# Transformer block: two feed-forward layers around a gated delta-rule token mixer

A Trainium2 kernel in Tile, and a series of changes to it. Each change is traced through the code, then its result is given.

The kernel runs a feed-forward layer, a mixer and a second feed-forward layer on feature-major activations, with every projection done as three matmuls over a high and low float32r split. `Stream` loads and splits weight units in the order of the spec lists, and `block` multiplies each unit by three column chunks into `ps` tiles that the following `flush` evacuates. Work around the matmuls is written as Python generators on named lanes; `tick`, `drain` and `drain_all` step them against a modelled time `pet`, which fixes the order in which instructions are written. The mixer computes keys, queries, values and gates, inverts triangular blocks in `solve_gen`, runs the chunk recurrence in `scan_gen` and forms its output in `o_gen`, with intermediates kept in DRAM. Tile orders the instructions and hands out the slots of pools such as `rows` (21), `smalls` (7) and `psum` (8).

## The inputs

The reference program's inputs, by name, type and shape:

~~~text
x_prompt: float32 [1, 1024, 1024]
x_sample: float32 [8, 4, 1024]
state_conv: float32 [1, 8, 3, 3072]
state_ssm: float32 [1, 8, 8, 128, 128]
ffn1_w_up: float32 [1, 1024, 5632]
ffn1_w_down: float32 [1, 2816, 1024]
ln1_g: float32 [1, 1024]
ln1_b: float32 [1, 1024]
w_in: float32 [1, 1024, 8208]
b_in: float32 [1, 8208]
gm_v_g: float32 [1, 1024]
gm_v_b: float32 [1, 1024]
gm_w_s: float32 [1, 8, 128, 128]
gm_b_s: float32 [1, 8, 128]
dn_conv_w: float32 [1, 4, 3072]
dn_a_log: float32 [1, 8]
dn_dt_bias: float32 [1, 8]
dn_norm_w: float32 [1, 128]
w_branch_a: float32 [1, 1024, 1024]
w_branch_b: float32 [1, 1024, 1024]
w_out: float32 [1, 1024, 1024]
ln2_g: float32 [1, 1024]
ln2_b: float32 [1, 1024]
ffn2_w_up: float32 [1, 1024, 5632]
ffn2_w_down: float32 [1, 2816, 1024]
ln3_g: float32 [1, 1024]
ln3_b: float32 [1, 1024]
~~~

## The kernel

This version passes the check below. Parts that the changes do not touch are left out, as marked.

~~~python
import math
from collections import deque
from contextlib import ExitStack
import numpy as np
import concourse.bacc as bacc
import concourse.bass as bass
import concourse.tile as tile
from concourse import mybir
from concourse.bass_utils import run_bass_kernel_spmd
F32 = mybir.dt.float32
F32R = mybir.dt.float32r
I32 = mybir.dt.int32
AF = mybir.ActivationFunctionType
ALU = mybir.AluOpType
AX = mybir.AxisListType
PSUM = bass.MemoryType.PSUM
DRAM = bass.MemoryType.DRAM
P = 128
NT = 1056
NP = 1024
C = 352
NC = 3
KT = 8
NFF = 22
NH = 8
NCH = 8
ALPHA = 2.0 ** 0.25
NROWS = 21
NSMALL = 7
GC = math.sqrt(2.0 / math.pi)
GA = 4
CI, CU, CO, CM1, CM2, CU4, CO4, CM1S, CM2S, CBM = 0, 128, 256, 384, 512, 640, 672, 704, 736, 768
CW = 776
UK, UQ, UV, UU, UGA, UGB, UZ = 0, 8, 16, 24, 32, 40, 48
PLN = 0
PB = 48
PCW = PB + 64
PNW = PCW + 96
PW = PNW + 1
RBD, RAL, RDT, RGG, RGB, RBS = 0, 16, 24, 32, 1056, 2080
RWID = 3104
# ... lines 42 to 59 left out
def units(w):
    n = w.shape[1] // P
    return np.ascontiguousarray(w.reshape(KT, P, n, P).transpose(2, 1, 0, 3))
def fm(v):
    return np.ascontiguousarray(v.reshape(-1, P).T)
def pack(inp):
# ... lines 66 to 73 left out
    b = a["b_in"][0]
    o = {"u": 0, "gv": 1024, "q": 2048, "k": 3072, "v": 4096, "z": 5120, "bd": 6144, "ga": 6160, "gb": 7184}
    order = ["k", "q", "v", "u", "ga", "gb", "z", "gv"]
    d["wm"] = units(np.concatenate([w[:, o[n]:o[n] + 1024] for n in order], 1))
# ... lines 78 to 98 left out
OUTS = {
# ... lines 100 to 113 left out
    def __init__(self, k, eng, fixed, rate):
        self.k, self.eng, self.fixed, self.rate = k, eng, fixed, rate
        self.end = 0.0
    def cost(self, name, kw):
        x = kw.get("in_") if name in ("tensor_reduce", "bn_stats") else kw.get("out")
        n = 1
        for d in x.shape[1:]:
            n *= d
        r = self.rate / 2 if name in ("tensor_scalar", "tensor_copy", "memset") and self.rate < 1.5 and self.rate > 1 else self.rate
        return self.fixed + n * r / 1000
    def __getattr__(self, name):
        f = getattr(self.eng, name)
        def call(*a, **kw):
            k = self.k
            c = self.cost(name, kw if "out" in kw or "in_" in kw else {"out": a[0]})
            self.end = max(self.end, k.cur) + c
            k.cur = self.end
            return f(*a, **kw)
        return call
class Core:
    def __init__(self, k, nc):
        self.tensor, self.sync = nc.tensor, nc.sync
        self.vector = Engine(k, nc.vector, 0.10, 1.04)
        self.scalar = Engine(k, nc.scalar, 0.19, 0.72)
        self.gpsimd = Engine(k, nc.gpsimd, 0.12, 2.2)
class Act:
    def __init__(self, k, name):
        self.k, self.name = k, name
        self.t = {}
    def drop(self):
        self.t = {}
    def tile(self, nm, c):
        if (nm, c) not in self.t:
            self.k.n += 1
            self.t[nm, c] = self.k.acts.tile([P, KT * C], F32R, name=f"{self.name}{nm}{c}_{self.k.n}", tag="act")
        return self.t[nm, c]
    def hi(self, k, c, n=1):
        return self.tile("h", c)[:, k * C:(k + n) * C]
    def lo(self, k, c, n=1):
        return self.tile("l", c)[:, k * C:(k + n) * C]
class Stream:
    def __init__(self, k, specs):
        self.k, self.specs = k, specs
        self.raw, self.parts = {}, {}
        self.nd = self.ns = 0
    def load_to(self, n):
        while self.nd < min(n, len(self.specs)):
            ap, w, _ = self.specs[self.nd]
            t = self.k.row(f"w{self.nd}", F32, w)
            self.k.nc.sync.dma_start(t, ap)
            self.raw[self.nd] = t
            self.nd += 1
    def split_to(self, n):
        k, nc = self.k, self.k.nc
        while self.ns < min(n, len(self.specs)):
            i = self.ns
            self.load_to(i + 1)
            k.cur = k.pet
            _, w, sc = self.specs[i]
            raw = self.raw.pop(i)
            hi = k.row(f"wh{i}", F32R, w)
            lo = k.row(f"wl{i}", F32R, w)
            if sc == 1.0:
                nc.scalar.copy(hi, raw)
                k.tt(lo, raw, hi.bitcast(F32), ALU.subtract, 2.0)
            else:
                nc.scalar.activation(hi, raw, AF.Copy, scale=sc)
# ... lines 181 to 183 left out
    def get(self, i):
        self.split_to(i + 1)
        return self.parts[i]
class Kern:
    def __init__(self, nc, tc, I, O, scratch=None):
        self.cur = 0.0
        self.nc, self.tc, self.I, self.O = Core(self, nc), tc, I, O
        self.dbg = scratch or {}
        self.pend = []
        self.lanes = {}
        self.pet = 0.0
        self.ssum = {}
        self.gdone, self.solved, self.combed, self.kdone, self.qdone = False, False, 0, 0, 0
        self.sct, self.scw, self.scn, self.vdone, self.zdone, self.odone, self.omm = {}, {}, {}, 0, 0, 0, 0
        self.n = 0
    def row(self, name, dt=F32, w=NT):
        self.n += 1
        return self.rows.tile([P, w], dt, name=f"{name}_{self.n}", tag="row")
    def small(self, name, w=C, dt=F32):
        self.n += 1
        return self.smalls.tile([P, w], dt, name=f"{name}_{self.n}", tag="sm")
    def tiny(self, name, w):
        self.n += 1
        return self.tinies.tile([P, w], F32, name=f"{name}_{self.n}", tag="ty")
    def big(self, name, w=4 * NT):
        self.n += 1
        return self.bigs.tile([P, w], F32, name=f"{name}_{self.n}", tag="big")
    def ps(self, name="ps"):
        self.n += 1
        return self.psum.tile([P, 512], F32, name=f"{name}_{self.n}", tag="ps")
    def scr(self, name, shape):
        if name in self.dbg:
            return self.O[name]
        return self.dram.tile(list(shape), F32, name="scr_" + name)
    def const(self, name, shape, dt=F32):
        return self.consts.tile(list(shape), dt, name=name)
    def tt(self, out, in0, in1, op, slack=0.4):
        v, g = self.nc.vector, self.nc.gpsimd
        n = 1
        for d in out.shape[1:]:
            n *= d
        tv, tg = max(v.end, self.cur) + 0.1 + n * 1.04e-3, max(g.end, self.cur) + 0.12 + n * 2.2e-3
        (g if tg < tv + slack else v).tensor_tensor(out=out, in0=in0, in1=in1, op=op)
    def flush(self):
        p, self.pend = self.pend, []
        for f in p:
            self.cur = self.pet
            f()
    def add_bg(self, g, lane=None, delay=0.0):
        if lane is None:
            self.n += 1
            lane = f"lane{self.n}"
        self.lanes.setdefault(lane, deque()).append([g, self.pet + delay])
        return g
    def later(self, delay, f):
        def g():
            f()
            return
            yield
        self.add_bg(g(), None, delay)
    def step(self, lane):
# ... lines 245 to 249 left out
        try:
            d = next(e[0])
            e[1] = max(self.cur, self.pet) + (0.3 if d is None else d)
        except StopIteration:
            q.popleft()
            if q:
                q[0][1] = max(q[0][1], self.pet)
            else:
                del self.lanes[lane]
    def tick(self):
        for lane in list(self.lanes):
            if lane in self.lanes:
                self.step(lane)
    def drain(self, g):
        while True:
            q = [q for q in self.lanes.values() if any(g is e[0] for e in q)]
            if not q:
                return
            self.pet = max(self.pet, q[0][0][1])
            self.tick()
    def drain_all(self):
        while self.lanes:
            self.pet = max(self.pet, min(q[0][1] for q in self.lanes.values()))
            self.tick()
    def piece(self, mm, evac):
        mm()
        self.flush()
        if evac is not None:
            self.pend.append(evac)
    def pe(self, n, t):
        self.pet += n * t
        self.cur = max(self.cur, self.pet)
    def mm3(self, ps, ui_lhs, rhs, ks, m=P):
        nc = self.nc
        n = len(ks)
        for i, kk in enumerate(ks):
            lh, ll = ui_lhs(kk)
            xh, xl = rhs(kk)
            nc.tensor.matmul(ps[:m, :C], lh, xh, start=(i == 0), stop=False)
            nc.tensor.matmul(ps[:m, :C], lh, xl, start=False, stop=False)
            nc.tensor.matmul(ps[:m, :C], ll, xh, start=False, stop=(i == n - 1))
            self.pe(3, 0.149)
            if i % 2:
                self.flush()
                self.tick()
    def unit_piece(self, ui, X, c, evac, m=P):
        hi, lo = self.st.get(ui)
        w = hi.shape[1] // KT
        ps = self.ps()
        def mm():
            self.mm3(ps, lambda k: (hi[:, k * w:(k + 1) * w], lo[:, k * w:(k + 1) * w]),
                     lambda k: (X.hi(k, c), X.lo(k, c)), range(KT), m)
        self.piece(mm, lambda: evac(ps))
    def rsqrt(self, y, x, t):
        nc = self.nc
        nc.vector.tensor_scalar(out=t.bitcast(I32), in0=x.bitcast(I32), scalar1=1, scalar2=None, op0=ALU.logical_shift_right)
        nc.vector.tensor_scalar(out=y.bitcast(I32), in0=t.bitcast(I32), scalar1=-1, scalar2=0x5F3759DF, op0=ALU.mult, op1=ALU.add)
        for _ in range(3):
            nc.vector.tensor_tensor(out=t, in0=y, in1=y, op=ALU.mult)
            nc.vector.scalar_tensor_tensor(out=t, in0=t, scalar=-0.5, in1=x, op0=ALU.mult, op1=ALU.mult)
            nc.vector.scalar_tensor_tensor(out=y, in0=t, scalar=1.5, in1=y, op0=ALU.add, op1=ALU.mult)
    def accv(self, f, c):
        return self.acc[f // 4][:, (f % 4) * NT + c * C:(f % 4) * NT + (c + 1) * C]
    def acc4(self, h, c):
        return self.acc[h].rearrange("p (k n) -> p k n", k=4)[:, :, c * C:(c + 1) * C]
    def sum_step(self, f, c):
        nc = self.nc
        if f == 0:
            return
        if f == 1:
            self.ssum[c] = self.small(f"ss{c}")
            self.tt(self.ssum[c], self.accv(0, c), self.accv(1, c), ALU.add)
        else:
            self.tt(self.ssum[c], self.ssum[c], self.accv(f, c), ALU.add)
    def ln_gen(self, c, which, emit):
        nc = self.nc
# ... lines 326 to 329 left out
        yield
        sq = []
        for h in range(2):
            a = self.acc4(h, c)
            v.scalar_tensor_tensor(out=a, in0=mu[:, :C].unsqueeze(1).to_broadcast([P, 4, C]), scalar=-1.0 / 1024, in1=a,
                                   op0=ALU.mult, op1=ALU.add)
            for i in range(2):
                sq.append(self.row("lsq", F32, 2 * C).rearrange("p (k n) -> p k n", k=2))
                nc.scalar.activation(sq[-1], a[:, 2 * i:2 * i + 2], AF.Square)
        yield -0.5
        s2 = self.small("s2")
# ... lines 341 to 370 left out
    def split_to(self, t):
        hi, lo, x = t
        self.nc.scalar.copy(hi, x)
        self.tt(lo, x, hi.bitcast(F32), ALU.subtract)
    def split_x(self, X, f, c, x32):
        self.nc.scalar.copy(X.hi(f, c), x32)
        self.tt(X.lo(f, c), x32, X.hi(f, c).bitcast(F32), ALU.subtract)
    DOWNS = [(2 * g, 2 * g + 1) for g in range(9)] + [(18,), (19, 20, 21)]
    def ffn_specs(self, i):
        out = []
        def up(j):
            for kind, o in (("a", 0), ("g", NFF)):
                out.append((self.I[f"wu{i}"][o + j].rearrange("p k c -> p (k c)"), 1024, 1.0, (kind, j)))
# ... lines 384 to 390 left out
    def ffn(self, base, X, wait, last):
# ... lines 392 to 399 left out
        H = {}
# ... lines 401 to 404 left out
            def ev_a(ps):
                hold["a"] = ps
# ... lines 407 to 420 left out
            def mm():
                self.mm3(ps, lambda j: (w[j][0][:, f * P:(f + 1) * P], w[j][1][:, f * P:(f + 1) * P]),
                         lambda j: (H[j][0][:, c * C:(c + 1) * C], H[j][1][:, c * C:(c + 1) * C]), js)
            def ev():
                a = self.accv(f, c)
                nc.vector.scalar_tensor_tensor(out=a, in0=ps[:, :C], scalar=0.25, in1=a, op0=ALU.mult, op1=ALU.add)
                if fin:
                    self.sum_step(f, c)
# ... lines 429 to 464 left out
        for c in range(NC):
            for f in range(KT):
                down(dj, f, c, True)
                if c == 1 and f == 0:
                    st.load_to(at["d", dj[-1]] + 3)
            self.pend.append(lambda c=c: last(c))
        return at["d", 21] + 1
    def mix_specs(self):
        I = self.I
        out = [(I["wbd"].rearrange("p k c -> p (k c)"), 128, 1.0, ("bd", 0))]
        def wm(kind, u0, j):
            out.append((I["wm"][u0 + j].rearrange("p k c -> p (k c)"), 1024, 1.0, (kind, j)))
        for kind, u0, js in (("k", 0, range(8)), ("q", 8, range(8)), ("v", 16, range(8)), ("z", 48, range(8)),
                             ("ga", 32, range(GA)), ("gv", 56, range(8)), ("ga", 32, range(GA, 8)), ("u", 24, range(8)),
                             ("gb", 40, range(8))):
            for j in js:
                wm(kind, u0, j)
        for kind, n in (("wba", "pa"), ("wbb", "pb")):
            for j in range(8):
                out.append((I[kind][j].rearrange("p k c -> p (k c)"), 1024, 1.0, (n, j)))
        for c in range(NC):
            for j in range(8):
                out.append((I["wo"][j].rearrange("p k c -> p (k c)"), 1024, 0.5, ("o", c * 8 + j)))
        return out
    def block(self, keys, X, evac, major=False, wait=None, done=None, start=None):
        st, at = self.st, self.at
        if major:
            st.split_to(at[keys[0]] + 2)
            for c in range(NC):
                if wait:
                    wait(c)
                for i, key in enumerate(keys):
                    if c == 0:
                        st.split_to(at[key] + 2)
                        st.load_to(at[key] + 4)
                        if start:
                            start(key)
                    self.unit_piece(at[key], X, c, lambda ps, key=key, c=c: evac(key, c, ps), 16 if key[0] == "bd" else P)
                if done:
                    self.pend.append(lambda c=c: done(c))
        else:
            for key in keys:
                st.split_to(at[key] + 1)
                st.load_to(at[key] + 3)
                if start:
                    start(key)
                for c in range(NC):
                    self.unit_piece(at[key], X, c, lambda ps, key=key, c=c: evac(key, c, ps))
                    if c == 0:
                        st.split_to(at[key] + 2)
                        st.load_to(at[key] + 4)
    def bias(self, u):
        return self.prm[:, PB + u:PB + u + 1]
# ... lines 518 to 530 left out
        def t3(name):
            return self.tiny(name, 72).rearrange("p (n x) -> p n x", x=8)
# ... lines 533 to 600 left out
    def conv_start(self, un):
# ... lines 602 to 604 left out
        sx = self.tinies.tile([P, 56], F32, name=f"sx{un}_{self.n}", tag="sx", bufs=6).rearrange("p (b x) -> p b x", x=7)
# ... lines 606 to 609 left out
    def conv_evac(self, pc, un, c, ps):
        a, b = self.nc.scalar.activation, self.bias(un)
        pc, sx = pc
        if c < 2:
            a(pc[:, c * C:(c + 1) * C], ps[:, 0:C], AF.Identity, bias=b)
        else:
            a(pc[:, 2 * C:NP], ps[:, 0:320], AF.Identity, bias=b)
            a(sx[:, :, 3:7], ps[:, 320:352].rearrange("p (b t) -> p b t", t=4), AF.Identity, bias=b)
# ... lines 618 to 636 left out
    def tr8(self, src):
        nc = self.nc
        pa, pb = self.ps("ta"), self.ps("tb")
        for n in range(8):
            nc.tensor.transpose((pa, pb)[n // 4][:, (n % 4) * P:(n % 4 + 1) * P], src[:, n * P:(n + 1) * P], self.ident)
        self.pe(8, 0.107)
        return pa, pb
    def mm8(self, lhs, rhs):
        nc = self.nc
        pa, pb = self.ps("ma"), self.ps("mb")
        for n in range(8):
            nc.tensor.matmul((pa, pb)[n // 4][:, (n % 4) * P:(n % 4 + 1) * P], lhs[:, n * P:(n + 1) * P], rhs[:, n * P:(n + 1) * P],
                             start=True, stop=True)
        self.pe(8, 0.218)
        return pa, pb
    def halves(self, x):
        return x[:, 0:512], x[:, 512:1024]
    def v3(self, x):
        return x.rearrange("p (n j) -> p n j", j=P)
    def bc(self, col, n0=0, n=8):
        return col[:, n0:n0 + n].unsqueeze(2).to_broadcast([P, n, P])
    def sumsq(self, pa, pb, ss, h):
        for n in range(8):
            j = self.small("sj", P)
            self.nc.scalar.activation(j, (pa, pb)[n // 4][:, (n % 4) * P:(n % 4 + 1) * P], AF.Square, accum_out=ss[:, h, n:n + 1])
    def k_gen(self, h, pc):
# ... lines 663 to 667 left out
        A = [hb[:, i * 1024:(i + 1) * 1024] for i in range(4)]
# ... lines 669 to 734 left out
    def rsi_gen(self):
# ... lines 736 to 741 left out
        v.scalar_tensor_tensor(out=self.rsi.rearrange("p h n -> p (h n)"), in0=x, scalar=0.5, in1=y, op0=ALU.mult, op1=ALU.mult)
        while self.qdone < 8:
            yield 1.0
        v.tensor_scalar(out=self.ssq, in0=self.ssq, scalar1=4e-6, scalar2=1.28e-4, op0=ALU.add, op1=ALU.mult)
    def v_gen(self, h, pc):
# ... lines 747 to 752 left out
        yield
        vt = self.row("vt", F32, 1024)
        for i, x in enumerate((pa, pb)):
            nc.vector.tensor_tensor(out=self.v3(self.halves(vt)[i]), in0=self.v3(x), in1=self.bc(self.rsi[:, h, :], 4 * i, 4), op=ALU.mult)
        yield
        nc.sync.dma_start(self.scvt[:, :, h, :].rearrange("n p j -> p n j"), self.v3(vt))
        self.vdone += 1
    def solve_gen(self):
        nc = self.nc
        v = nc.vector
        while self.kdone < 8:
            yield 1.0
        yield 4.0
        Ab, Tb = self.big("sA", 4096), self.big("sT", 4096)
        for h in range(8):
            for s in range(2):
                p0 = h * 16 + s * 8
                nc.sync.dma_start(Ab[p0:p0 + 8, :].rearrange("n (i j) -> n i j", j=64),
                                  self.scN[h, s * 64:(s + 1) * 64, :, s * 64:(s + 1) * 64].rearrange("i n j -> n i j"))
        nc.gpsimd.memset(Tb, 0.0)
        nc.gpsimd.memset(Tb[:, 0:4096:65], 1.0)
        A, T = Ab.rearrange("p (i j) -> p i j", j=64), Tb.rearrange("p (c j) -> p c j", j=64)
        yield 8.0
        cost = 0.0
        m0, m1 = self.row("sP", F32, 1024), self.row("sQ", F32, 1024)
        def prod(e, i, c0, o, m):
            n, w = min(16, i - c0), i - c0
            x = m[:, o:o + n * w].rearrange("p (c j) -> p c j", j=w)
            e.tensor_tensor(out=x, in0=T[:, c0:c0 + n, c0:i], in1=A[:, i, c0:i].unsqueeze(1).to_broadcast([P, n, w]), op=ALU.mult)
            return c0, n, x
        def fold(i, c0, n, x):
            v.tensor_reduce(out=T[:, c0:c0 + n, i:i + 1].rearrange("p c j -> p (c j)"), in_=x, axis=AX.X, op=ALU.add)
        for i in range(1, 64):
            b1 = prod(nc.gpsimd if i > 32 else v, i, 16, 0, m1) if i > 16 else None
            b0 = prod(v, i, 0, 0, m0)
            if v.end > self.pet + 1.5:
                yield -1.0
            fold(i, *b0)
            late = [prod(v, i, c0, o, m0) for c0, o in ((32, 0), (48, 512)) if i > c0]
            if late and v.end > self.pet + 1.5:
                yield -1.0
            for b in late:
                fold(i, *b)
            if b1:
                fold(i, *b1)
            if v.end > self.pet + 1.5:
                yield -1.0
        for s in range(4):
            nc.scalar.copy(A[:, s * 16:(s + 1) * 16, :], T[:, :, s * 16:(s + 1) * 16].rearrange("p c j -> p j c"))
            yield
        nc.sync.dma_start(self.scT, Tb)
        nc.sync.dma_start(self.scTn, Ab)
        self.solved = True
    def comb_gen(self, h):
        nc = self.nc
        while not self.solved:
            yield 1.0
        tt = self.row(f"tt{h}", F32, 1024)
        t3 = self.v3(tt)
        b4 = self.scT.rearrange("(h s n) (j i) -> h s j n i", s=2, n=8, i=64)
        bn = self.scTn.rearrange("(h s n) (j i) -> h s j n i", s=2, n=8, i=64)
        for s in range(2):
            nc.sync.dma_start(t3[s * 64:(s + 1) * 64, :, s * 64:(s + 1) * 64], b4[h, s])
        nc.gpsimd.memset(t3[64:128, :, 0:64], 0.0)
        tn = self.row(f"tn{h}", F32, 1024)
        nc.sync.dma_start(tn[0:64, 0:512].rearrange("p (n j) -> p n j", j=64), bn[h, 0])
# ... lines 819 to 835 left out
        nc.scalar.copy(t3[0:64, :, 64:128], px[0:64].rearrange("p (n j) -> p n j", j=64))
        yield
        nc.vector.tensor_tensor(out=t3, in0=t3, in1=self.bc(self.brk[:, h, :]), op=ALU.mult)
        yield
        nc.sync.dma_start(self.sctt[:, :, h, :].rearrange("n p j -> p n j"), t3)
        self.combed += 1
    def scan_load(self, c):
        nc = self.nc
        b = self.big(f"sc{c}", 4096)
        t = [b[:, i * 1024:(i + 1) * 1024] for i in range(4)]
        for i in (2, 0, 1, 3):
            nc.sync.dma_start(t[i], (self.scvt, self.sctt, self.sckp, self.sckt)[i][c].rearrange("p h j -> p (h j)"))
        self.sct[c] = t
    def mm4(self, lhs, rhs, g):
        nc = self.nc
        ps = self.ps("ma")
        for i in range(4):
            h = slice((4 * g + i) * P, (4 * g + i + 1) * P)
            nc.tensor.matmul(ps[:, i * P:(i + 1) * P], lhs[:, h], rhs[:, h], start=True, stop=True)
        self.pe(4, 0.218)
        return ps
    def scan_gen(self, g):
        nc = self.nc
        v = nc.vector
        sl = slice(g * 512, (g + 1) * 512)
        S = None
        while self.combed < 8:
            yield 1.0
        yield 5.0 * g
        for c in range(8):
            while c not in self.sct:
                yield 0.5
            vt, tt, kp, kt = self.sct[c]
            if c:
                x = self.mm4(kp, S, g)
                yield
                r = vt[:, sl]
                v.scalar_tensor_tensor(out=r, in0=x, scalar=-1.0, in1=r, op0=ALU.mult, op1=ALU.add)
                yield
            x = self.mm4(tt, vt, g)
            yield
            while self.omm < c:
                yield 0.3
            if c not in self.scw:
                self.scw[c] = [self.row(n, F32, 1024) for n in ("W", "S", "sq", "sk")]
                for y, n in zip(self.scw[c][2:], (self.scqp, self.scqk)):
                    nc.sync.dma_start(y, n[c].rearrange("p h j -> p (h j)"))
            W, S2, qp, qk = self.scw[c]
            eT = self.eTot.rearrange("p (h n) -> p h n", h=8)[:, 4 * g:4 * g + 4, c]
            if c:
                t = self.cur
                nc.gpsimd.tensor_tensor(out=self.v3(S2[:, sl]), in0=self.v3(S[:, sl]), in1=self.bc(eT, 0, 4), op=ALU.mult)
                self.cur = t
            nc.scalar.copy(W[:, sl], x)
            yield
            x = self.mm4(kt, W, g)
            yield
            if c:
                v.tensor_tensor(out=S2[:, sl], in0=x, in1=S2[:, sl], op=ALU.add)
            else:
                v.tensor_copy(S2[:, sl], x)
            self.scn[c] = self.scn.get(c, 0) + 1
            if self.scn[c] == 2:
                self.add_bg(self.o_gen(c, qp, qk, S, W), f"o{c % 2}")
                if c < 6:
                    self.scan_load(c + 2)
            S = S2
            yield
        nc.sync.dma_start(self.O["sp"].rearrange("p h j -> p (h j)")[:, sl], S[:, sl])
    def o_gen(self, c, qp, qk, S, W):
        nc = self.nc
        po = self.ps("oa"), self.ps("ob")
        for h in range(8):
            o = po[h // 4][:, (h % 4) * P:(h % 4 + 1) * P]
            sl = slice(h * P, (h + 1) * P)
            if c:
                nc.tensor.matmul(o, qp[:, sl], S[:, sl], start=True, stop=False)
            nc.tensor.matmul(o, qk[:, sl], W[:, sl], start=(c == 0), stop=True)
            if h % 2:
                self.pe(4, 0.218)
                if h == 7:
                    self.omm += 1
                yield 0.0
        z = self.row("zr", F32, 1024)
        nc.sync.dma_start(self.v3(z), self.scz[:, :, c * P:(c + 1) * P].rearrange("h p t -> p h t"))
        on = self.row("on", F32, 1024)
        yield from self.o_norm(po, P, on, self.ssq[:, :, c])
        yield
        pt = self.ps("pt"), self.ps("pt")
        for h in range(8):
            nc.tensor.transpose(pt[h // 4][:, (h % 4) * P:(h % 4 + 1) * P], on[:, h * P:(h + 1) * P], self.ident)
        self.pe(8, 0.107)
        yield
        for i, x in enumerate(pt):
            zz = self.halves(z)[i]
            nc.vector.scalar_tensor_tensor(out=zz, in0=x, scalar=self.nwh, in1=zz, op0=ALU.mult, op1=ALU.mult)
        yield
        nc.sync.dma_start(self.scyb[:, :, c * P:(c + 1) * P].rearrange("h p t -> p h t"), self.v3(z))
        self.odone += 1
    def o_norm(self, po, m, on, eq):
        nc = self.nc
        v = nc.vector
        nb = len(po)
        nh = nb * 4
        ms, x, y, t = self.tiny("ms", nh), self.tiny("ox", nh), self.tiny("oy", nh), self.tiny("ot", nh)
        for i in range(nh):
            j = self.small("sj", P)
            nc.scalar.activation(j[0:m], po[i // 4][0:m, (i % 4) * P:(i % 4 + 1) * P], AF.Square, accum_out=ms[0:m, i:i + 1])
        yield
        v.scalar_tensor_tensor(out=x[0:m], in0=ms[0:m], scalar=1.0 / 128, in1=eq[0:m], op0=ALU.mult, op1=ALU.add)
        self.rsqrt(y[0:m], x[0:m], t[0:m])
        for i in range(nb):
            v.tensor_tensor(out=self.v3(on)[0:m, 4 * i:4 * i + 4], in0=self.v3(po[i])[0:m], in1=self.bc(y, 4 * i, 4)[0:m], op=ALU.mult)
    def sample_gen(self, i):
        nc = self.nc
        v = nc.vector
        mm, tr, ident = nc.tensor.matmul, nc.tensor.transpose, self.ident
        hs = slice(4 * i, 4 * i + 4)
        while self.vdone < 8:
            yield 1.0
        S0 = []
# ... lines 957 to 963 left out
        D = self.row("Ds", F32, 896)
        nc.sync.dma_start(D[0:32, 768:896], self.scGs[hs, :].rearrange("h j -> (h j)").partition_broadcast(32))
        yield 4.0
        kv = self.row("kv", F32, 1024)
        kt, vt = self.halves(kv)
        sq = self.row("ssq", F32, 512)
        for g, (dst, off) in enumerate(((kt, 0), (None, 32), (vt, 64))):
            pt = self.ps("st")
            for h in range(4):
# ... lines 973 to 975 left out
            if g < 2:
                nc.scalar.activation(sq[0:32], pt[0:32], AF.Square)
            if g != 1:
                nc.scalar.copy(dst[0:32], pt[0:32])
# ... lines 980 to 999 left out
        def mask(o):
            return self.cst[0:32, o:o + 32].unsqueeze(1).to_broadcast(m4)
# ... lines 1002 to 1045 left out
        Z = [self.row("Z", F32, 1024), self.row("Z", F32, 1024)]
# ... lines 1047 to 1074 left out
        W = kS[0:32, 0:512]
# ... lines 1076 to 1117 left out
    def biased(self, ps, b):
        x, s = self.small("gx"), self.small("gq")
        self.nc.scalar.activation(x, ps[:, 0:C], AF.Identity, bias=b)
        self.nc.scalar.activation(s, x, AF.Square, scale=math.sqrt(0.044715))
        return x, s
    def gelu2(self, x, s, out=None):
        nc = self.nc
        nc.vector.scalar_tensor_tensor(out=s, in0=s, scalar=1.0, in1=x, op0=ALU.add, op1=ALU.mult)
        yield
        nc.scalar.activation(s, s, AF.Tanh, scale=GC)
        yield
        nc.vector.scalar_tensor_tensor(out=s if out is None else out, in0=s, scalar=1.0, in1=x, op0=ALU.add, op1=ALU.mult)
# ... lines 1130 to 1202 left out
    def mixer(self, base, X, wait, last, x1s):
# ... lines 1204 to 1229 left out
        self.scks = sc("ks", (P, 8, 96))
        self.scz, self.scyb = sc("z", (8, P, NT)), sc("yb", (8, P, NT))
        scg = {n: sc(n, (8, P, NT)) for n in ("ga", "gb")}
        scya = sc("ya", (NC, P, KT, C))
        bdf = self.row("bdf")
        pcs = {}
        gts, hold, gens, mx, vtm = {}, {}, {}, {}, {}
        def start(key):
            kind, h = key
            if kind in "kqv":
                pcs[key] = self.conv_start({"k": 0, "q": 8, "v": 16}[kind] + h)
        def evac(key, c, ps):
            kind, h = key
            if kind == "bd":
                nc.scalar.activation(bdf[0:16, c * C:(c + 1) * C], ps[0:16, 0:C], AF.Identity, bias=bbd)
                if c == 2:
                    self.add_bg(self.bd_gen(bdf), "bd", 0.6)
                return
            un = {"k": 0, "q": 8, "v": 16}[kind] + h
            self.conv_evac(pcs[key], un, c, ps)
            if c == 2:
                pc = pcs.pop(key)
                f = {"k": self.k_gen, "q": self.q_gen, "v": self.v_gen}[kind]
                gens[key] = self.add_bg(f(h, pc), f"{kind}{h % 2}", 0.8)
        kqv = [(n, h) for n in "kqv" for h in range(8)]
        self.block([("bd", 0)] + kqv[:3], X, evac, major=True, wait=wait, start=start)
        gens["rsi"] = self.add_bg(self.rsi_gen())
        gens["solve"] = self.add_bg(self.solve_gen(), "delta")
        self.block(kqv[3:], X, evac, start=start)
        def z_gen(j, c, z, t):
            v.scalar_tensor_tensor(out=z, in0=t, scalar=1.0, in1=z, op0=ALU.add, op1=ALU.mult)
            yield
            nc.sync.dma_start(self.scz[j, :, c * C:(c + 1) * C], z)
            self.zdone += 1
        def evac_z(key, c, ps):
            j = key[1]
            z, t = self.small("z"), self.small("tz")
            nc.scalar.activation(z, ps[:, 0:C], AF.Identity, bias=self.bias(UZ + j))
            nc.scalar.activation(t, ps[:, 0:C], AF.Tanh, scale=0.5, bias=hbias[:, 16 + j:17 + j])
            self.add_bg(z_gen(j, c, z, t), None, 0.8)
        def g_gen(dst, t):
            nc.gpsimd.tensor_scalar(out=t, in0=t, scalar1=1.0, scalar2=None, op0=ALU.add)
            yield
            nc.sync.dma_start(dst, t)
        def evac_g(key, c, ps):
            kind, j = key
            t = self.small("tg")
            i = (0 if kind == "ga" else 8) + j
            nc.scalar.activation(t, ps[:, 0:C], AF.Tanh, scale=0.5, bias=hbias[:, i:i + 1])
            self.add_bg(g_gen(scg[kind][j, :, c * C:(c + 1) * C], t), None, 0.8)
        sg = [self.add_bg(self.sample_gen(i), "samp") for i in range(2)]
        self.block([("z", j) for j in range(8)], X, evac_z)
        self.block([("ga", j) for j in range(GA)], X, evac_g)
        self.flush()
        self.drain(sg[1])
        cb = [self.add_bg(self.comb_gen(h), "comb") for h in range(8)]
        def gt_gen(j, c, x, t):
            yield from self.gelu2(x, t, gts[j][:, c * C:(c + 1) * C])
            gts["n", j] = gts.get(("n", j), 0) + 1
        def evac_gv(key, c, ps):
            kind, j = key
            if c == 0:
                gts[j] = self.row(f"gt{j}")
            self.add_bg(gt_gen(j, c, *self.biased(ps, self.bias(56 + j))), None, 1.0)
            if c == 2:
                if not vtm:
                    vtm.update({n: self.row(f"vtm{n}", F32, 1024) for n in range(9)})
                gens["gv", j] = self.add_bg(self.gv_gen(j, gts, vtm), "gv", 1.0)
        self.block([("gv", j) for j in range(8)], X, evac_gv)
        gens["ln"] = self.add_bg(self.gvln_gen(vtm, hold))
        def gv_done():
            hold["vtm"] = 1
            return
            yield
        self.flush()
        self.add_bg(gv_done(), "gv")
        self.block([("ga", j) for j in range(GA, 8)], X, evac_g)
        self.flush()
        self.drain(gens["solve"])
        self.drain(gens["ln"])
        self.drain(cb[7])
        def u_gen(j, c, x, u):
            yield from self.gelu2(x, u)
            while hold["mixed"] <= j:
                yield 0.5
            v.scalar_tensor_tensor(out=u, in0=mx[j][:, c * C:(c + 1) * C], scalar=0.5, in1=u, op0=ALU.mult, op1=ALU.mult)
            yield
            nc.sync.dma_start(scya[c, :, j, :], u)
        def evac_u(key, c, ps):
            self.add_bg(u_gen(key[1], c, *self.biased(ps, self.bias(UU + key[1]))), None, 1.0)
        hold["mixed"] = 0
        def mix(j):
            if j < 8:
                mx[j] = self.row(f"mx{j}")
                gens["x", j] = self.add_bg(self.mix_gen(j, vtm, hold, mx[j]), "mix")
        def start_u(key):
            mix(key[1] + 1)
        mix(0)
        self.scan_load(0)
        self.scan_load(1)
        self.block([("u", j) for j in range(8)], X, evac_u, start=start_u)
        self.flush()
        self.drain_all()
        for g in range(2):
            self.add_bg(self.scan_gen(g), f"scan{g}")
        def load_split(Y, src, c):
            for k in range(0, KT, 3):
                n = min(3, KT - k)
                x = self.row("yr")[:, 0:n * C]
                nc.sync.dma_start(x.rearrange("p (k n) -> p k n", k=n), src(c, k, n))
                yield 3.5
                self.split_to((Y.hi(k, c, n), Y.lo(k, c, n), x))
                yield -1.0
        YB, YA = Act(self, "yb"), Act(self, "ya")
        def done_g(c):
            gens["a", c] = self.add_bg(load_split(YA, lambda c, k, n: scya[c, :, k:k + n, :], c))
        self.block([("gb", j) for j in range(5)], X, evac_g)
        self.block([("gb", j) for j in range(5, 8)], X, evac_g, major=True, done=done_g)
        X.drop()
        M = []
        tg = {}
        scpa = sc("pa", (8, P, NT))
        def mv(f, c):
            return M[f // 4][:, (f % 4) * NT + c * C:(f % 4) * NT + (c + 1) * C]
        def start_p(key):
            kind, j = key
            if kind == "pb":
                tg[key] = [self.row(f"{n}{j}") for n in ("ga", "gb", "pa")]
                for x, n in zip(tg[key], (scg["ga"], scg["gb"], scpa)):
                    nc.sync.dma_start(x, n[j])
                self.later(4.0, lambda: gate(key))
        def gate(key):
            if len(tg[key]) == 3:
                ga, pa = tg[key][0], tg[key].pop()
                self.tt(ga, ga, pa, ALU.mult, 4.0)
        def evac_p(key, c, ps):
            kind, j = key
            sl = slice(c * C, (c + 1) * C)
            if kind == "pa":
                t = self.small("pa")
                nc.scalar.copy(t, ps[:, 0:C])
                self.later(0.8, lambda: nc.sync.dma_start(scpa[j][:, sl], t))
                return
            gate(key)
            ga, gb = tg[key]
            v.tensor_tensor(out=gb[:, sl], in0=ps[:, 0:C], in1=gb[:, sl], op=ALU.mult)
            self.tt(mv(j, c), gb[:, sl], ga[:, sl], ALU.add, 1.0)
        def done_a(c):
            gens["b", c] = self.add_bg(load_split(YB, lambda c, k, n: self.scyb[k:k + n, :, c * C:(c + 1) * C].rearrange("k p n -> p k n"), c))
        def wait_of(k):
            def w(c):
                self.flush()
                if (k, c) not in gens:
                    return
                self.drain(gens[k, c])
            return w
        pb, pa = [("pb", j) for j in range(8)], [("pa", j) for j in range(8)]
        self.block(pa[:3], YA, evac_p, major=True, wait=wait_of("a"), start=start_p)
        self.block(pa[3:5], YA, evac_p, start=start_p)
        self.flush()
        self.drain_all()
# ... lines 1391 to 1393 left out
        MM = Act(self, "mm")
# ... lines 1395 to 1404 left out
        def done_b(c):
            gens["m", c] = self.add_bg(m_gen(c), None, 1.0)
        self.block(pb[:3], YB, evac_p, major=True, wait=wait_of("b"), start=start_p)
        self.block(pb[3:5], YB, evac_p, start=start_p)
        self.block(pb[5:], YB, evac_p, major=True, done=done_b, start=start_p)
# ... lines 1410 to 1418 left out
                def evac_o(ps, f=f, c=c):
                    a = self.accv(f, c)
                    v.tensor_tensor(out=a, in0=a, in1=ps[:, 0:C], op=ALU.add)
                    self.sum_step(f, c)
# ... lines 1423 to 1425 left out
    def build(self, ctx, upto="all"):
# ... lines 1427 to 1429 left out
        self.consts = e(tc.tile_pool(name="consts", bufs=1))
        self.rows = e(tc.tile_pool(name="rows", bufs=NROWS))
        self.bigs = e(tc.tile_pool(name="bigs", bufs=2))
        self.acts = e(tc.tile_pool(name="acts", bufs=6))
        self.smalls = e(tc.tile_pool(name="smalls", bufs=NSMALL))
        self.tinies = e(tc.tile_pool(name="tinies", bufs=11))
        self.psum = e(tc.tile_pool(name="psum", bufs=8, space=PSUM))
        self.dram = e(tc.tile_pool(name="dram", bufs=1, space=DRAM))
# ... lines 1438 to 1450 left out
        X = Act(self, "x")
# ... lines 1452 to 1461 left out
        def wait_x(c):
            for g in range(4):
                lo, hi = (t.rearrange("p (k n) -> p k n", k=2) for t in (X.lo(2 * g, c, 2), X.hi(2 * g, c, 2)))
                x = self.acc4(g // 2, c)[:, g % 2 * 2:g % 2 * 2 + 2]
                nc.scalar.copy(hi, x)
                nc.vector.tensor_tensor(out=lo, in0=x, in1=hi.bitcast(F32), op=ALU.subtract)
                nc.gpsimd.tensor_scalar(out=x, in0=x, scalar1=ALPHA, scalar2=None, op0=ALU.mult)
        gens = {}
        def waiter(w):
            def f(c):
                self.flush()
                self.drain(gens[w, c])
            return f
        def laster(w, emit):
            def f(c):
                gens[w, c] = self.add_bg(self.ln_gen(c, w, emit), None, 1.0)
            return f
        X1, X2 = Act(self, "x1"), Act(self, "x2")
        x1s = self.scr("x1", (NC, P, KT, C))
        def norm_x(X, s, f, c, z, g, b):
            if s == 0:
                nc.scalar.activation(X.hi(f, c), z, AF.Identity, scale=g, bias=b)
                nc.vector.tensor_scalar(out=z, in0=z, scalar1=g, scalar2=b, op0=ALU.mult, op1=ALU.add)
            else:
                self.tt(X.lo(f, c), z, X.hi(f, c).bitcast(F32), ALU.subtract)
        def emit1(s, f, c, z, g, b):
            norm_x(X1, s, f, c, z, g, b)
            if s and f % 4 == 3:
                nc.sync.dma_start(x1s[c, :, f - 3:f + 1, :], self.acc4(f // 4, c))
        def emit2(s, f, c, z, g, b):
            norm_x(X2, s, f, c, z, g, b)
            if s:
                nc.scalar.activation(z, z, AF.Copy, scale=ALPHA)
        def emit3(s, f, c, z, g, b):
            if s:
                y = self.small("y")
                nc.scalar.activation(y, z, AF.Identity, scale=g, bias=b)
                nc.sync.dma_start(O["y"][f, :, c * C:(c + 1) * C], y)
# ... lines 1500 to 1513 left out
def make(nc, ins, outs, upto="all", scratch=None):
    I = {n: nc.dram_tensor("in_" + n, a.shape, mybir.dt.from_np(a.dtype), kind="ExternalInput").ap() for n, a in ins.items()}
    O = {n: nc.dram_tensor("out_" + n, s, F32, kind="ExternalOutput").ap() for n, s in outs.items()}
    with tile.TileContext(nc) as tc, ExitStack() as ctx:
        Kern(nc, tc, I, O, scratch).build(ctx, upto)
def kernel(**inputs):
    ins = pack(inputs)
    nc = bacc.Bacc("TRN2", target_bir_lowering=False, num_devices=1)
    make(nc, ins, OUTS)
    r = run_bass_kernel_spmd(nc, [{"in_" + n: a for n, a in ins.items()}], core_ids=[0])
    return unpack({n: r.results[0]["out_" + n] for n in OUTS})
~~~

## The check

Each version is built for the chip and then run in the instruction-level simulator with its race detector on. The run must end, and the outputs must be finite and agree with the reference within bounds. A version can fail by a data race (a PSUM bank conflict among them), a semaphore race, a deadlock, NaN or inf, wrong values, a read of memory that it has not written, or a refusal by the build. The simulator fills memory that was never written with NaN and refuses most reads of bytes that still belong to an earlier tile. Tile gives a tile its slot at its first write; tiles of one tag take their slots in the order in which the code first writes them, while other ready work may be reordered; a deadlock over slots is found when the kernel is built.

## Change 1, to the kernel above

This one passes the check and is taken as given; a later change starts from it.

~~~diff
--- before.py
+++ after.py
@@ -28,7 +28,7 @@
 NROWS = 21
 NSMALL = 7
 GC = math.sqrt(2.0 / math.pi)
-GA = 4
+GA, GB = 6, 3
 CI, CU, CO, CM1, CM2, CU4, CO4, CM1S, CM2S, CBM = 0, 128, 256, 384, 512, 640, 672, 704, 736, 768
 CW = 776
 UK, UQ, UV, UU, UGA, UGB, UZ = 0, 8, 16, 24, 32, 40, 48
@@ -291,7 +291,7 @@
             self.pe(3, 0.149)
             if i % 2:
                 self.flush()
-                self.tick()
+            self.tick()
     def unit_piece(self, ui, X, c, evac, m=P):
         hi, lo = self.st.get(ui)
         w = hi.shape[1] // KT
@@ -475,8 +475,8 @@
         def wm(kind, u0, j):
             out.append((I["wm"][u0 + j].rearrange("p k c -> p (k c)"), 1024, 1.0, (kind, j)))
         for kind, u0, js in (("k", 0, range(8)), ("q", 8, range(8)), ("v", 16, range(8)), ("z", 48, range(8)),
-                             ("ga", 32, range(GA)), ("gv", 56, range(8)), ("ga", 32, range(GA, 8)), ("u", 24, range(8)),
-                             ("gb", 40, range(8))):
+                             ("ga", 32, range(GA)), ("gv", 56, range(8)), ("ga", 32, range(GA, 8)), ("gb", 40, range(GB)), ("u", 24, range(8)),
+                             ("gb", 40, range(GB, 8))):
             for j in js:
                 wm(kind, u0, j)
         for kind, n in (("wba", "pa"), ("wbb", "pb")):
@@ -782,14 +782,18 @@
             return c0, n, x
         def fold(i, c0, n, x):
             v.tensor_reduce(out=T[:, c0:c0 + n, i:i + 1].rearrange("p c j -> p (c j)"), in_=x, axis=AX.X, op=ALU.add)
+        def ahead():
+            return v.end > self.pet + 0.8
         for i in range(1, 64):
             b1 = prod(nc.gpsimd if i > 32 else v, i, 16, 0, m1) if i > 16 else None
             b0 = prod(v, i, 0, 0, m0)
-            if v.end > self.pet + 1.5:
+            while ahead():
                 yield -1.0
             fold(i, *b0)
+            while ahead():
+                yield -1.0
             late = [prod(v, i, c0, o, m0) for c0, o in ((32, 0), (48, 512)) if i > c0]
-            if late and v.end > self.pet + 1.5:
+            while ahead():
                 yield -1.0
             for b in late:
                 fold(i, *b)
@@ -842,9 +846,9 @@
     def scan_load(self, c):
         nc = self.nc
         b = self.big(f"sc{c}", 4096)
-        t = [b[:, i * 1024:(i + 1) * 1024] for i in range(4)]
-        for i in (2, 0, 1, 3):
-            nc.sync.dma_start(t[i], (self.scvt, self.sctt, self.sckp, self.sckt)[i][c].rearrange("p h j -> p (h j)"))
+        t = [b[:, i * 1024:(i + 1) * 1024] for i in range(4)] + [self.row(f"sq{c}", F32, 1024), self.row(f"sk{c}", F32, 1024)]
+        for x, s in zip(t[2:3] + t[:2] + t[3:], (self.sckp, self.scvt, self.sctt, self.sckt, self.scqp, self.scqk)):
+            nc.sync.dma_start(x, s[c].rearrange("p h j -> p (h j)"))
         self.sct[c] = t
     def mm4(self, lhs, rhs, g):
         nc = self.nc
@@ -861,11 +865,14 @@
         S = None
         while self.combed < 8:
             yield 1.0
-        yield 5.0 * g
+        if not self.sct:
+            self.scan_load(0)
+            self.scan_load(1)
+        yield 6.0 + 5.0 * g
         for c in range(8):
             while c not in self.sct:
                 yield 0.5
-            vt, tt, kp, kt = self.sct[c]
+            vt, tt, kp, kt, qp, qk = self.sct[c]
             if c:
                 x = self.mm4(kp, S, g)
                 yield
@@ -1303,7 +1310,7 @@
             yield
         self.flush()
         self.add_bg(gv_done(), "gv")
-        self.block([("ga", j) for j in range(GA, 8)], X, evac_g)
+        self.block([("ga", j) for j in range(GA, 8)] + [("gb", j) for j in range(GB)], X, evac_g)
         self.flush()
         self.drain(gens["solve"])
         self.drain(gens["ln"])
@@ -1343,7 +1350,7 @@
         YB, YA = Act(self, "yb"), Act(self, "ya")
         def done_g(c):
             gens["a", c] = self.add_bg(load_split(YA, lambda c, k, n: scya[c, :, k:k + n, :], c))
-        self.block([("gb", j) for j in range(5)], X, evac_g)
+        self.block([("gb", j) for j in range(GB, 5)], X, evac_g)
         self.block([("gb", j) for j in range(5, 8)], X, evac_g, major=True, done=done_g)
         X.drop()
         M = []
~~~

## Change 2, on top of change 1

This one passes the check and is taken as given; a later change starts from it.

~~~diff
--- before.py
+++ after.py
@@ -797,9 +797,11 @@
                 yield -1.0
             for b in late:
                 fold(i, *b)
+            while ahead():
+                yield -1.0
             if b1:
                 fold(i, *b1)
-            if v.end > self.pet + 1.5:
+            while ahead():
                 yield -1.0
         for s in range(4):
             nc.scalar.copy(A[:, s * 16:(s + 1) * 16, :], T[:, :, s * 16:(s + 1) * 16].rearrange("p c j -> p j c"))
@@ -846,9 +848,9 @@
     def scan_load(self, c):
         nc = self.nc
         b = self.big(f"sc{c}", 4096)
-        t = [b[:, i * 1024:(i + 1) * 1024] for i in range(4)] + [self.row(f"sq{c}", F32, 1024), self.row(f"sk{c}", F32, 1024)]
-        for x, s in zip(t[2:3] + t[:2] + t[3:], (self.sckp, self.scvt, self.sctt, self.sckt, self.scqp, self.scqk)):
-            nc.sync.dma_start(x, s[c].rearrange("p h j -> p (h j)"))
+        t = [b[:, i * 1024:(i + 1) * 1024] for i in range(4)]
+        for i in (2, 0, 1, 3):
+            nc.sync.dma_start(t[i], (self.scvt, self.sctt, self.sckp, self.sckt)[i][c].rearrange("p h j -> p (h j)"))
         self.sct[c] = t
     def mm4(self, lhs, rhs, g):
         nc = self.nc
@@ -865,14 +867,11 @@
         S = None
         while self.combed < 8:
             yield 1.0
-        if not self.sct:
-            self.scan_load(0)
-            self.scan_load(1)
-        yield 6.0 + 5.0 * g
+        yield 5.0 * g
         for c in range(8):
             while c not in self.sct:
                 yield 0.5
-            vt, tt, kp, kt, qp, qk = self.sct[c]
+            vt, tt, kp, kt = self.sct[c]
             if c:
                 x = self.mm4(kp, S, g)
                 yield
~~~

## Change 3, to the kernel above

~~~diff
--- before.py
+++ after.py
@@ -896,7 +896,7 @@
                 v.tensor_copy(S2[:, sl], x)
             self.scn[c] = self.scn.get(c, 0) + 1
             if self.scn[c] == 2:
-                self.add_bg(self.o_gen(c, qp, qk, S, W), f"o{c % 2}")
+                self.add_bg(self.o_gen(c, qp, qk, S, W), "o")
                 if c < 6:
                     self.scan_load(c + 2)
             S = S2
@@ -904,6 +904,8 @@
         nc.sync.dma_start(self.O["sp"].rearrange("p h j -> p (h j)")[:, sl], S[:, sl])
     def o_gen(self, c, qp, qk, S, W):
         nc = self.nc
+        z = self.row("zr", F32, 1024)
+        nc.sync.dma_start(self.v3(z), self.scz[:, :, c * P:(c + 1) * P].rearrange("h p t -> p h t"))
         po = self.ps("oa"), self.ps("ob")
         for h in range(8):
             o = po[h // 4][:, (h % 4) * P:(h % 4 + 1) * P]
~~~

The change puts all `o_gen` generators on one lane, `"o"`, and adds a `zr` row and its load from `scz` at the head of `o_gen`. Two things are to be checked: whether the added `zr` row leaves enough `row` slots for the tiles written before its release, and whether `omm` still reaches `c` for each `scan_gen` wait with the `o_gen` calls serialized.

`o_gen` now opens with a `zr` row and its load, but the old pair after the matmul loop still stands and rebinds `z`. The first row's only access is its own load from `scz`, whose stores were all written before `scan_gen` was added. It is freed when that load lands and needs nothing later. Two lanes could hold two `zr` and two `on` rows, four in all; one lane holds at most two `zr` and one `on`, three. The 21 slots meet no higher demand from `o_gen`.

At chunk c a `scan_gen` waits for `self.omm` to reach c, before it takes the rows of `self.scw[c]`, so only one chunk's `W`, `sq` and `sk` rows can await their output matmuls. That wait needs the `o_gen` calls of chunks 0 to c - 1, each queued once `scn` reaches 2. Neither `o_gen` nor `o_norm` has a wait loop, so each lane head runs to its end and the next follows. Eight calls give eight increments, and the largest wait is 7.

Verdict: it passes the check.

Result: the version passed the check.

## Change 4, on top of change 2

~~~diff
--- before.py
+++ after.py
@@ -1309,7 +1309,7 @@
             yield
         self.flush()
         self.add_bg(gv_done(), "gv")
-        self.block([("ga", j) for j in range(GA, 8)] + [("gb", j) for j in range(GB)], X, evac_g)
+        self.block([("ga", j) for j in range(GA, 8)], X, evac_g)
         self.flush()
         self.drain(gens["solve"])
         self.drain(gens["ln"])
~~~

The change removes the first `GB` `gb` units from the block before `drain(gens["solve"])`, leaving `mix_specs` and the later `gb` blocks as they are. Two things are to be checked: whether every slice of `scg["gb"]` that `start_p` loads has been written by `evac_g`'s generators, and whether `drain(gens["solve"])` ends with `solve_gen` in whatever state the shorter block leaves it.

`mix_specs` still lists `("gb", 40, range(GB))` ahead of `u`, so the stream passes over and splits the weights of `gb` units 0, 1 and 2. A slice of `scg["gb"]` is written only by the store in `g_gen`, which `evac_g` adds, and `evac_g` runs only for keys given to a `block`. The remaining `gb` blocks are `range(GB, 5)` and `range(5, 8)`: units 3, 4, 5, 6 and 7. With `GB` equal to 3, units 0 to 2 have no matmul, no `Tanh` and no store.

`drain(gens["solve"])` raises `pet` and ticks generators already on lanes. None of them is a `g_gen` for units 0 to 2, so whatever state `solve_gen` is in, this drain cannot supply those slices.

They are read later. `start_p` for `("pb", 0)` issues `nc.sync.dma_start(x, n[j])` with `n` equal to `scg["gb"]` and `j` equal to 0. All 128 by 1056 elements of that slice were never written, so the load brings in NaN.

Verdict: it produces NaN or inf.

Result: the version produced NaN or inf.

~~~text
NonfiniteError: scr_gb_6580 has 135168 nan elements, 100%
~~~

## Change 5, to the kernel above

~~~diff
--- before.py
+++ after.py
@@ -28,7 +28,7 @@
 NROWS = 21
 NSMALL = 7
 GC = math.sqrt(2.0 / math.pi)
-GA = 4
+GA, GB = 6, 3
 CI, CU, CO, CM1, CM2, CU4, CO4, CM1S, CM2S, CBM = 0, 128, 256, 384, 512, 640, 672, 704, 736, 768
 CW = 776
 UK, UQ, UV, UU, UGA, UGB, UZ = 0, 8, 16, 24, 32, 40, 48
~~~

The change raises `GA` from 4 to 6, moving two `ga` units ahead of the `gv` block, and defines a constant `GB`. Two things are to be checked: whether the order of units in `mix_specs` still matches the order in which `mixer` consumes them, and whether the moved units leave the background generators enough `row`, `small` and `ps` slots to reach their drains without deadlock.

`mix_specs` lists `ga` over `range(GA)`, then `gv`, then `ga` over `range(GA, 8)`, and `mixer` calls its blocks with the same two ranges around `gv`. Both read the one constant. With 6, the `gv` specs start at index 39 instead of 37, `ga` 6 and 7 take 47 and 48, and `u` still starts at 49. Each `evac_g` takes its bias column and its slice of `scg` from `j`, so position does not matter to it. `GB` has no reader.

A `ga` piece takes one `ps` tile, freed by its `Tanh` evacuation, and one `small`, freed by the store in `g_gen`, which has no wait loop. Its rows are weights only: two units split and two raw, 6 of 21, the same as the `z` units and `ga` 0 to 3 that already run beside `sample_gen`. The `gt` and nine `vtm` rows still come after `self.drain(sg[1])`. Under the later drains, each `if` test in `solve_gen` yields at most once, so every resumption moves it forward.

Verdict: it passes the check.

Result: the version passed the check.

## Change 6, on top of change 3

~~~diff
--- before.py
+++ after.py
@@ -194,7 +194,7 @@
         self.pet = 0.0
         self.ssum = {}
         self.gdone, self.solved, self.combed, self.kdone, self.qdone = False, False, 0, 0, 0
-        self.sct, self.scw, self.scn, self.vdone, self.zdone, self.odone, self.omm = {}, {}, {}, 0, 0, 0, 0
+        self.sct, self.scw, self.scn, self.vdone, self.zdone = {}, {}, {}, 0, 0
         self.n = 0
     def row(self, name, dt=F32, w=NT):
         self.n += 1
@@ -842,9 +842,9 @@
     def scan_load(self, c):
         nc = self.nc
         b = self.big(f"sc{c}", 4096)
-        t = [b[:, i * 1024:(i + 1) * 1024] for i in range(4)]
-        for i in (2, 0, 1, 3):
-            nc.sync.dma_start(t[i], (self.scvt, self.sctt, self.sckp, self.sckt)[i][c].rearrange("p h j -> p (h j)"))
+        t = [b[:, i * 1024:(i + 1) * 1024] for i in range(4)] + [self.row(f"sq{c}", F32, 1024), self.row(f"sk{c}", F32, 1024)]
+        for x, s in zip(t[2:3] + t[:2] + t[3:], (self.sckp, self.scvt, self.sctt, self.sckt, self.scqp, self.scqk)):
+            nc.sync.dma_start(x, s[c].rearrange("p h j -> p (h j)"))
         self.sct[c] = t
     def mm4(self, lhs, rhs, g):
         nc = self.nc
@@ -861,11 +861,14 @@
         S = None
         while self.combed < 8:
             yield 1.0
-        yield 5.0 * g
+        if not self.sct:
+            self.scan_load(0)
+            self.scan_load(1)
+        yield 6.0 + 5.0 * g
         for c in range(8):
             while c not in self.sct:
                 yield 0.5
-            vt, tt, kp, kt = self.sct[c]
+            vt, tt, kp, kt, qp, qk = self.sct[c]
             if c:
                 x = self.mm4(kp, S, g)
                 yield
@@ -874,13 +877,9 @@
                 yield
             x = self.mm4(tt, vt, g)
             yield
-            while self.omm < c:
-                yield 0.3
             if c not in self.scw:
-                self.scw[c] = [self.row(n, F32, 1024) for n in ("W", "S", "sq", "sk")]
-                for y, n in zip(self.scw[c][2:], (self.scqp, self.scqk)):
-                    nc.sync.dma_start(y, n[c].rearrange("p h j -> p (h j)"))
-            W, S2, qp, qk = self.scw[c]
+                self.scw[c] = self.row("W", F32, 1024), self.row("S", F32, 1024)
+            W, S2 = self.scw[c]
             eT = self.eTot.rearrange("p (h n) -> p h n", h=8)[:, 4 * g:4 * g + 4, c]
             if c:
                 t = self.cur
@@ -915,11 +914,7 @@
             nc.tensor.matmul(o, qk[:, sl], W[:, sl], start=(c == 0), stop=True)
             if h % 2:
                 self.pe(4, 0.218)
-                if h == 7:
-                    self.omm += 1
-                yield 0.0
-        z = self.row("zr", F32, 1024)
-        nc.sync.dma_start(self.v3(z), self.scz[:, :, c * P:(c + 1) * P].rearrange("h p t -> p h t"))
+                yield
         on = self.row("on", F32, 1024)
         yield from self.o_norm(po, P, on, self.ssq[:, :, c])
         yield
@@ -933,7 +928,6 @@
             nc.vector.scalar_tensor_tensor(out=zz, in0=x, scalar=self.nwh, in1=zz, op0=ALU.mult, op1=ALU.mult)
         yield
         nc.sync.dma_start(self.scyb[:, :, c * P:(c + 1) * P].rearrange("h p t -> p h t"), self.v3(z))
-        self.odone += 1
     def o_norm(self, po, m, on, eq):
         nc = self.nc
         v = nc.vector
@@ -1269,16 +1263,12 @@
             nc.scalar.activation(z, ps[:, 0:C], AF.Identity, bias=self.bias(UZ + j))
             nc.scalar.activation(t, ps[:, 0:C], AF.Tanh, scale=0.5, bias=hbias[:, 16 + j:17 + j])
             self.add_bg(z_gen(j, c, z, t), None, 0.8)
-        def g_gen(dst, t):
-            nc.gpsimd.tensor_scalar(out=t, in0=t, scalar1=1.0, scalar2=None, op0=ALU.add)
-            yield
-            nc.sync.dma_start(dst, t)
         def evac_g(key, c, ps):
             kind, j = key
             t = self.small("tg")
             i = (0 if kind == "ga" else 8) + j
             nc.scalar.activation(t, ps[:, 0:C], AF.Tanh, scale=0.5, bias=hbias[:, i:i + 1])
-            self.add_bg(g_gen(scg[kind][j, :, c * C:(c + 1) * C], t), None, 0.8)
+            self.later(0.8, lambda: nc.sync.dma_start(scg[kind][j, :, c * C:(c + 1) * C], t))
         sg = [self.add_bg(self.sample_gen(i), "samp") for i in range(2)]
         self.block([("z", j) for j in range(8)], X, evac_z)
         self.block([("ga", j) for j in range(GA)], X, evac_g)
@@ -1327,8 +1317,6 @@
         def start_u(key):
             mix(key[1] + 1)
         mix(0)
-        self.scan_load(0)
-        self.scan_load(1)
         self.block([("u", j) for j in range(8)], X, evac_u, start=start_u)
         self.flush()
         self.drain_all()
~~~

The change moves the `sq` and `sk` loads into `scan_load`, removes the `omm` wait and `odone`, starts the scan loads inside `scan_gen`, and replaces `g_gen` with a delayed store. Two things are to be checked: whether the gates that `gate` and `evac_p` read from `scg` hold the values the reference needs, and whether `row` slots suffice however far `scan_gen` runs ahead of `o_gen`.

`g_gen` added 1.0 to the `Tanh` tile before its store; `self.later(0.8, ...)` stores the bare tile, and `gate` and `evac_p` multiply by it with nothing added. Every gate is 1 too small. That fault needs a run to show; a slot deadlock is met first, at the build.

Without the `omm` wait, the chunk loop of `scan_gen` waits only for `self.sct`, which `scan_gen` fills itself. A chunk costs it about 6.2 in charges and yields, an `o_gen` about 12.8, and all `o_gen` share one lane. By chunk 3, `o_gen` of chunk 1 has just begun. It holds S0, W1, sq1, sk1 and `zr`; queued chunk 2 holds S1, W2, sq2, sk2; chunk 3 holds S2, S3, sq3, sk3; `scan_load(4)` holds sq4, sk4. These 15 rows and 6 weight rows (two units split, two raw) fill all 21.

`nc.scalar.copy(W[:, sl], x)` needs a 22nd. `mm4(kt, W, g)` waits for that copy, and the remaining `o_gen` matmuls and unit pieces are written behind it on the same engine, whose written order `tc.manual_schedule()` keeps, so no row is freed.

Verdict: it deadlocks.

Result: the version deadlocked.

~~~text
DeadlockException: Deadlock detected!
Tile W_2168_15619 (needed by I-15622, InstTensorCopy from kernel.py::131) is waiting for a slot of tag 'row' of pool 'rows' (bufs=21); all of that tag's slots are held by S_2095_15257, S_2108_15345, S_2144_15477, S_2169_15620, W_2107_15344, W_2143_15476, sk1_2083_15183, sk2_2106_15331, sk3_2142_15462, sk4_2161_15593, sq1_2082_15182, sq2_2105_15330, sq3_2141_15461, sq4_2160_15592, w127_2115_15363, w128_2164_15608, wh125_2113_15359, wh126_2162_15604, wl125_2114_15360, wl126_2163_15605, zr_2155_15571.
If the tiles on a line above must be live at the same time, raise bufs= for their tag or give some of them another tag.
  line 1512, in kernel: make(nc, ins, OUTS)
  line 1507, in make: with tile.TileContext(nc) as tc, ExitStack() as ctx:
~~~
